# A change to a kernel

A Trainium2 kernel in raw Bass. Each change is traced through the code before it is run; then its result is given, and at the end why.

## The inputs

From the reference program:

~~~python
D_MODEL = 1024
BATCH = 1
SEQ = 256
DEPTH = 1
GRID_W = 64
CTX_LEN = 256
HEAD_DIM = 64
N_Q_HEADS = 8
N_KV_HEADS = 2
Q_PER_KV = N_Q_HEADS // N_KV_HEADS
ATTN_WIDTH = N_Q_HEADS * HEAD_DIM
KV_WIDTH = N_KV_HEADS * HEAD_DIM
WINDOW = 128
BLOCK = 128
ROPE_BASE = 10000.0
ROPE_PAIRS = HEAD_DIM // 4
CONV_WIDTH = D_MODEL // 2
CONV_K = 3
PEER_HEADS = 8
PEER_KEY_DIM = 256
PEER_N_KEYS = 128
PEER_N_EXPERTS = PEER_N_KEYS * PEER_N_KEYS
PEER_TOPK = 16
PEER_CHUNK = 128
N_MOD = 6
EPS = 1e-6
NEG_INF = -1e30
PROJ_SIZES = (ATTN_WIDTH, KV_WIDTH, KV_WIDTH, CONV_WIDTH, CONV_WIDTH, CONV_WIDTH, D_MODEL, D_MODEL)
PROJ_WIDTH = sum(PROJ_SIZES)
PROJ_SPLITS = tuple(int(s) for s in np.cumsum(PROJ_SIZES)[:-1])
KV_START = ATTN_WIDTH
KV_END = ATTN_WIDTH + 2 * KV_WIDTH
CHUNK = 64
N_META = 16
Q_BLOCK = 128
MLA_HEADS = 8
MLA_Q_RANK = 384
MLA_KV_RANK = 256
MLA_NOPE = 128
MLA_ROPE = 64
MLA_V = 128
ROPE_HALF = MLA_ROPE // 2
ROPE_THETA = 10000.0
GLA_HEADS = 4
GLA_DV = D_MODEL
def setup_inputs(seed=0):
    out = dict(first_inputs(seed))
    for name, value in second_inputs(seed + 1).items():
        if name != "x":
            out[name + "_2"] = value
    return out
def setup_inputs(seed=0):
    import zlib
    import numpy as np
    out = dict(_drawn_inputs(seed))
    spreads = {}
    factors = {'attn_sink': 5.771,
     'mla_q_norm_2': 8.0,
     'mla_kv_norm_2': 7.13,
     'qn_nope_2': 8.0,
     'qn_pe_2': 8.0,
     'kn_nope_2': 8.0,
     'kn_pe_2': 8.0,
     'gla_norm_2': 30.064,
     'gla_b_a_2': 3.889,
     'norm_ffn_2': 8.0}
    for name, (base, spread) in spreads.items():
        noise = np.random.default_rng([zlib.crc32(name.encode()), seed]).standard_normal(out[name].shape)
        drawn = base * np.exp(spread * noise) if base else spread * noise
        out[name] = jnp.asarray(drawn.astype(out[name].dtype))
    for name, factor in factors.items():
        out[name] = (out[name] * factor).astype(out[name].dtype)
    return out
~~~

## The kernel

This version passes the check below. Parts that the changes do not touch are left out, as marked.

~~~python
import math
import numpy as np
import concourse.bass as bass
from concourse import mybir
F32 = mybir.dt.float32
F32R = mybir.dt.float32r
U32 = mybir.dt.uint32
ALU = mybir.AluOpType
ACT = mybir.ActivationFunctionType
AX_X = mybir.AxisListType.X
P = 128
D = 1024
KD = D // P
T = 256
NT = T // P
CTX = 256
META = 16
TM = T + META
EPS = 1e-6
NEG = -1.0e30
HEAD = 64
# ... lines 22 to 29 left out
UNIT = KD * P
HALF = UNIT // 2
HLRING = 4
# ... lines 33 to 42 left out
B_STAT = (3, 7)
# ... lines 44 to 66 left out
    at, n = {}, 0
# ... lines 68 to 111 left out
    at, n = unit_table()
# ... lines 113 to 124 left out
    at, n = {}, 0
    for key, size in table:
        at[key] = (n, size)
# ... lines 128 to 145 left out
        first = i % (2 * half) < half
# ... lines 147 to 157 left out
    place = np.where((i % HEAD < 32)[:, None], pos[None, :] // 64, pos[None, :] % 64).astype(f32)
# ... lines 159 to 163 left out
    first = {"rot": rotation(16), "cos": np.cos(angle), "sin": np.sin(angle),
             "mask": mask.transpose(1, 0, 2).reshape(P, -1)}
# ... lines 166 to 186 left out
    def __init__(self, unit, ready, pairs, rows, cols, engine, take):
        self.unit, self.ready, self.pairs, self.rows, self.cols = unit, ready, pairs, rows, cols
        self.engine, self.take = engine, take
        self.start, self.stop = True, True
        self.each = ()
        self.split = None
def build(nc, stream, xc, metaT, vectors, common, consts1, consts2, keys1, keys2, w_a2, out):
    units, n_units = unit_table()
    top = [(nc.sbuf_base + 31) // 32 * 8]
    def place(name, shape, dtype=F32, at=None):
        size = math.prod(shape[1:])
        where = top[0] if at is None else at
        t = nc.alloc_sbuf_tensor_at(name, shape, dtype, offset=4 * where)
        if at is None:
            top[0] += (size + 7) // 8 * 8
        return t, where
    ring, ring_at = place("ring", [P, RING, UNIT])
    ring_lo, _ = place("ring_lo", [P, RING, UNIT], F32R, at=ring_at)
    resid, _ = place("resid", [P, KD, T])
    s_area, s_at = place("s_area", [P, NT * HEADS * 2 * P])
    arena, arena_base = place("arena", [P, P * T])
    gbuf, gbuf_at = place("gbuf", [P, 10240])
    keybuf, _ = place("keybuf", [P, 2 * P])
    tmpbuf, _ = place("tmpbuf", [P, 2 * P])
    zeros, _ = place("zeros", [P, ZEROS])
    place("late_rest", [P, 4 * P])
    hl, _ = place("hl", [P, HLRING, 2, HALF], F32R, at=gbuf_at)
    hsplit, _ = place("hsplit", [P, 2, KD, T], F32R, at=gbuf_at + 2 * HLRING * HALF)
    csplit, _ = place("csplit", [P, CRING, 2, T], F32R, at=gbuf_at + 2 * HLRING * HALF)
    vec_at, n_vec = offsets(VECS)
    con_at, n_con = offsets(CONSTS)
    vec, _ = place("vec", [P, n_vec])
    con, _ = place("con", [P, n_con])
    mod, _ = place("mod", [P, 48, 2])
    scale1, _ = place("scale1", [P, KD, 2])
    scale2, _ = place("scale2", [P, KD])
    small, _ = place("small", [P, 32])
    half_gate, _ = place("half_gate", [P, KD])
    twice_w, _ = place("twice_w", [P, 2, KD])
    onesbuf, _ = place("onesbuf", [P, P])
    topbuf, _ = place("topbuf", [P, 2, TOPK])
    gring, _ = place("gring", [P, GATE_RING, P])
    assert top[0] * 4 <= nc.sbuf_usable_end, (top[0] * 4, nc.sbuf_usable_end)
    def v_(name, i=0, n=1):
        a = vec_at[name][0] + i
        return vec[:, a:a + n]
# ... lines 233 to 235 left out
    ident, blk64, iota, ones = c_("ident"), c_("blk64"), c_("iota"), onesbuf[:, :]
    class Space:
        def __init__(self, tensor, size):
            self.t, self.n, self.at = tensor, size, 0
# ... lines 240 to 251 left out
    ps = nc.alloc_psum_tensor("ps", [P, 8, 512], F32)
    sems = {}
    def S(name):
        if name not in sems:
            sems[name] = nc.alloc_semaphore(name)
        return sems[name]
# ... lines 258 to 263 left out
    for unit in range(n_units):
# ... lines 265 to 276 left out
    sq1 = A1.take(KD, T + CTX)
# ... lines 278 to 283 left out
    sga, sgv, mixed = A1.take(KD, T), A1.take(KD, T), A1.take(KD, T)
# ... lines 285 to 292 left out
    G1.at = 3 * 2 * HALF
    rs1 = G1.take(2, 512)
# ... lines 295 to 303 left out
    hin, n2, sq2 = named("hin", KD, TM), named("n2", KD, TM), named("sq2", KD, TM)
# ... lines 305 to 315 left out
    G2.at = 2 * HLRING * HALF - 2 * TM
# ... lines 317 to 346 left out
    whi_early, _ = place("whi_early", [P, WHI, UNIT], F32R, at=s_at)
    whi_a, _ = place("whi_a", [P, 1, UNIT], F32R, at=gbuf_at + whi_first)
    whi_b, _ = place("whi_b", [P, 2, UNIT], F32R, at=gbuf_at + whi_rest)
    assert hin.shape[1] * TM >= 4 * GLA_HEADS * P and P == T // 2
    def over(first, *sizes):
        at = arena_at(first)
# ... lines 353 to 374 left out
    q_area = arena[:, P * T - 16 * T:]
# ... lines 376 to 383 left out
    K.at = (K.at + 7) // 8 * 8
    picks_pos, _ = place("picks_pos", [P, 64], U32, at=gbuf_at + K.at)
    picks_key, _ = place("picks_key", [P, 2, 64], U32, at=gbuf_at + K.at + 64)
    picks_at, _ = place("picks_at", [P, 2, 64], U32, at=gbuf_at + K.at + 192)
    K.take(320)
    late, _ = place("late", [P, LATE, P], at=gbuf_at + K.at)
# ... lines 390 to 396 left out
    tiles = []
    taken = {"act": 0, "dve": 0}
    group_of = {}
    def tile(group, unit, ready, pairs, rows, cols, engine, take):
        t = Tile(unit, ready, pairs, rows, cols, engine, take)
        if engine:
            taken[engine] += 1
        t.n, t.seq, t.bank = len(tiles), taken.get(engine, 0), len(tiles) % NPROJ
        tiles.append(t)
        group_of.setdefault(group, []).append(t.n)
    def std_pairs(unit, rhs, k=KD, at=0):
        return [(slot(unit)[:, at + i * P:at + (i + 1) * P], rhs[:, i]) for i in range(k)]
    split_units, split_words, split_first = [], [], []
    split_at = {}
    SPLIT_LEAD = 2
# ... lines 412 to 417 stand in the diff
        p = place_of[unit]
        return ring_lo[:, p, :] if p < RING else s_lo[:, p - RING, :]
    def split_h1(kind, eng):
        if kind == "act":
            eng.copy(h1_parts[:, 0, :, :], h1[:, :, 0:T]).then_inc(S("h1_hi"), 1)
# ... lines 423 to 433 left out
    def split_tile(group, unit, ready, hi, lo, cols, engine, take, k=KD, at=0, words=UNIT):
        if unit not in split_units:
            split_units.append(unit)
# ... lines 437 to 443 stand in the diff
        j = split_units.index(unit)
        low = low_of(unit)
# ... lines 446 to 451 left out
    def split_weights(kind, eng, j):
        u, n = split_units[j], split_words[j]
        if kind == "act":
# ... lines 455 to 458 left out
            eng.copy(whi(j)[:, 0:n], slot(u)[:, 0:n]).then_inc(S("w_hi"), 1)
# ... lines 460 to 475 left out
    def take_times(dst, other, scalar=None):
# ... lines 477 to 482 left out
    for i, u in enumerate(units["mod_row"]):
        group, pair = i // 4, i % 4
# ... lines 485 to 532 left out
        for _ in range((0, 2, 2, 1)[j]):
# ... lines 534 to 562 left out
            tile("fill1", u, None, pairs, P, T, "dve", take_copy(gc_b[:, i, :]))
        elif i < 8:
            tile("fill1", u, None, pairs, P, T, "dve", conv_take(i - 4))
        elif i < 12:
            tile("fill1", u, None, pairs, P, T, "dve", take_times(cg_b[:, i - 8, :], conv_b[:, i - 8, :]))
        elif i < 20:
            split_tile("fill1", u, ("h1_split", 1), *h1_two, T, "act", take_gate(sga[:, i - 12, :]))
        else:
            split_tile("fill1", u, ("h1_split", 1), *h1_two, T, "act", take_gate(sgv[:, i - 20, :]))
# ... lines 572 to 578 left out
            mod_tile("fill1")
# ... lines 580 to 592 left out
    for i, u in enumerate(units["attn_out"]):
        weigh_here(MODS_OUT["attn_out"][i])
        for s in range(2):
# ... lines 596 to 605 stand in the diff
            mod_tile("out1")
    assert weighed[0] == len(mod_tile_of) == 32
    mixed_taken = taken["dve"]
    def resid_take(n, scalar):
        def f(kind, eng, src):
            dst = resid[:, n, :]
            if scalar is None:
                return eng.scalar_tensor_tensor(dst, src, 0.5, dst, ALU.mult, ALU.add)
# ... lines 614 to 621 stand in the diff
    token_root = small[:, 26:28]
    def group2(key, dst, ready, rhs, n, engine="act", k=KD, per=1, make=take_copy, width=None):
        for i, u in enumerate(units[key]):
            for s in range(per):
# ... lines 626 to 630 left out
    def group3(key, dst, ready, parts, n, k=KD, per=1, make=take_copy):
# ... lines 632 to 656 left out
    for half, u in enumerate(units["ukv_v"]):
# ... lines 658 to 689 left out
        split_tile("w_out", u, None, mixed2_hi, mixed2_lo, T, "dve", resid_take(n, None))
    tiles[group_of["w_out"][0]].each = ("mixed2_split",)
    mixed2_first = tiles[group_of["wo_gla"][0]].seq
    conv_taken = max(tiles[n].seq for n in group_of["fill1"] if tiles[n].engine == "dve" and tiles[n].cols == T)
# ... lines 694 to 698 left out
    def chain(ins, eng):
        key = "dve_chain" if eng is dve_eng[0] else "act_chain"
        chained[key] = chained.get(key, 0) + 1
        ins.then_inc(S(key), 1)
        eng.wait_ge(S(key), chained[key])
    dve_eng = [None]
    def passes(pe, out_ap, w, m, start, stop):
        pe.matmul(out_ap, w[0], m[0], start=start, stop=False)
        pe.matmul(out_ap, w[1], m[0], start=False, stop=False)
        return pe.matmul(out_ap, w[0], m[1], start=False, stop=stop)
# ... lines 709 to 731 left out
    def take_tiles(kind, eng, numbers):
        for n in numbers:
            t = tiles[n]
            for m in weigh_at.get(n, ()):
                weigh_mod(kind, eng, m)
            if n == fill_at[FILL_SPLIT - SPLIT_LEAD - 1]:
                split_h1(kind, eng)
            for j in split_at.get(n, ()):
                split_weights(kind, eng, j)
            if t.engine == kind:
                eng.wait_ge(S("tile_done"), n + 1)
                t.take(kind, eng, ps[0:t.rows, t.bank, 0:t.cols]).then_inc(S("taken_" + kind), 1)
# ... lines 744 to 775 left out
    norm_count = [0, 0, 0]
    TWICE_ID = 2
    class Norm:
        def __init__(self, src, squares, n, cols, groups, lhs, width, root, ready, gain, dst=None, done=None, apply=None, fill=None,
                     each=None, done_each=None, before_square=None, beside=None):
# ... lines 781 to 804 left out
        def act(self, eng):
            self.act_squares(eng)
            self.act_roots(eng)
# ... lines 808 to 895 left out
    EARLY = 3
    def early_hi(act, b, half, table="wq"):
        unit, h = units[f"{table}{b}"][0] + half // 2, halves(b, table) + half
# ... lines 899 to 903 left out
    def early_lo(dve, b, half, table="wq"):
        unit, h = units[f"{table}{b}"][0] + half // 2, halves(b, table) + half
        dve.wait_ge(S("split_hi"), h + 1)
        dve.tensor_tensor(hl[:, h % HLRING, 1, :], slot(unit)[:, half % 2 * HALF:(half % 2 + 1) * HALF],
                          hl[:, h % HLRING, 0, :].bitcast(F32), ALU.subtract).then_inc(S("split_lo"), 1)
    def before_square(b):
        def f(act, k):
            if k == KD - 2:
                early_hi(act, b, 0)
                early_hi(act, b, 1)
            if k == KD - 1:
                early_hi(act, b, 2)
        return f
    ENTER_LAG = 2
    def enter_peer(b, gain):
        def f(dve, root):
            for k in range(KD + ENTER_LAG):
# ... lines 921 to 927 left out
                hi, lo = hsplit[:, 0, j, :].bitcast(F32), hsplit[:, 1, j, :]
# ... lines 929 to 934 left out
    def enter_act(act, b):
        for k in range(KD):
            act.wait_ge(S("peer_in"), (b - 1) * KD + k + 1)
            if b == 1:
                ins = act.activation(hsplit[:, 0, k, :], h_full[:, k, :], ACT.Identity, bias=mod[:, 24 + k, 0:1])
            else:
                ins = act.copy(hsplit[:, 0, k, :], h_full[:, k, :])
            ins.then_inc(S("hsplit_hi"), 1)
    class NormX:
        def __init__(self):
            norm_count[0] += 1
            norm_count[1] += 1
            norm_count[2] += 1
            self.root = rs1[:, 0, :]
        def act(self, act):
            for part in range(2):
                k = slice(part * KD // 2, (part + 1) * KD // 2)
                act.wait_ge(S(f"x_loaded{part}"), 16)
                act.activation(sq1[:, k, :], xin[:, k, :], ACT.Square).then_inc(S("x_squared"), 1)
            act.wait_ge(S("norm_inverted"), 1)
            act.sqrt(self.root, self.root).then_inc(S("norm_rooted"), 1)
        def dve_presum(self, dve):
# ... lines 957 to 961 left out
            dve.tensor_tensor(sq1[:, 0, :], sq1[:, 0, :], sq1[:, KD // 2, :], ALU.add).then_inc(S("norm_squared"), 1)
        def pe(self, pe):
            pe.wait_ge(S("ones_ready"), 1)
            pe.wait_ge(S("norm_squared"), 1)
            pe.matmul(ps[:, B_STAT[0], :], ones, sq1[:, 0, :], start=True, stop=True).then_inc(S("norm_summed"), 1)
        def dve(self, dve):
            dve.wait_ge(S("norm_summed"), 1)
            chain(dve.tensor_scalar(self.root, ps[:, B_STAT[0], :], 1.0 / D, EPS, ALU.mult, ALU.add), dve)
            dve.reciprocal(self.root, self.root).then_inc(S("norm_inverted"), 1)
            dve.wait_ge(S("norm_rooted"), 1)
            apply_h1(dve, self.root)
    norm_x = NormX()
    def pe_turn_row(pe, g):
        pe.wait_ge(S("mod_row_taken"), g + 1)
        for n in range(4 * g, 4 * g + 4):
# ... lines 977 to 984 stand in the diff
            norm_count[0] += 2
            norm_count[1] += 2
            norm_count[2] += KD + 1
            self.both = rs2[:, self.g0 % 2, 0:TM]
            self.once = once_root
        def weights_dve(self, dve):
            g = v_("final", 0, KD)
            chain(dve.tensor_tensor(twice_w[:, 0, :], g, g, ALU.mult), dve)
            dve.tensor_scalar(twice_w[:, 0, :], twice_w[:, 0, :], EPS, None, ALU.add).then_inc(S("twice_squared"), 1)
            dve.tensor_tensor(twice_w[:, 1, :], g, v_("norm_mix", 0, KD), ALU.mult)
        def weights_act(self, act):
            act.wait_ge(S("twice_squared"), 1)
            act.sqrt(twice_w[:, 0, :], twice_w[:, 0, :]).then_inc(S("twice_ready"), 1)
        def act(self, act):
# ... lines 999 to 1001 left out
            for k in range(KD):
                act.wait_ge(S("peer_out"), k + 1)
                act.activation(sq2[:, k, 0:T], resid[:, k, :], ACT.Square, scale=twice_w[:, 0, k:k + 1])\
                   .then_inc(S("norm_squared"), 1)
# ... lines 1006 to 1022 left out
        def pe(self, pe):
            pe.wait_ge(S("peer_out"), B_STAT[self.g0 % 2] + 1)
            for k in range(KD):
                pe.wait_ge(S("norm_squared"), self.s0 + k + 1)
                mm = pe.matmul(ps[:, B_STAT[self.g0 % 2], 0:TM], ones, sq2[:, k, :], start=(k == 0), stop=(k == KD - 1))
            mm.then_inc(S("norm_summed"), 1)
            pe.wait_ge(S("norm_squared"), self.s0 + KD + 1)
            for k in range(KD):
                mm = pe.matmul(ps[:, B_STAT[(self.g0 + 1) % 2], 0:T], ones, hin[:, k, 0:T], start=(k == 0), stop=(k == KD - 1))
            mm.then_inc(S("norm_summed"), 1)
# ... lines 1033 to 1048 left out
            dve.tensor_scalar(once, once_sums[:, 0:T], 1.0 / D, EPS, ALU.mult, ALU.add).then_inc(S("norm_inverted"), 1)
# ... lines 1050 to 1069 left out
    class NormGla:
        def __init__(self):
            self.id, self.g0, self.s0 = norm_count
            self.r0 = self.g0 - 1
            norm_count[0] += 1
            norm_count[1] += 2
            norm_count[2] += 2
        def act(self, act):
# ... lines 1078 to 1082 left out
            for n in range(2):
                act.wait_ge(S("norm_summed"), self.g0 + n + 1)
                act.activation(gla_root[:, n, :], ps[:, B_STAT[(self.g0 + n) % 2], :], ACT.Ln, scale=1.0 / 256,
                               bias=eps).then_inc(S("norm_inverted"), 1)
# ... lines 1087 to 1089 left out
        def pe(self, pe):
            for n in range(2):
                pe.wait_ge(S("norm_squared"), self.s0 + n + 1)
                for h in range(2):
                    for i in range(2):
                        mm = pe.matmul(ps[:, B_STAT[(self.g0 + n) % 2], h * T:(h + 1) * T], ones,
                                       hin[:, 4 * n + 2 * h + i, 0:T], start=(i == 0), stop=(i == 1))
                mm.then_inc(S("norm_summed"), 1)
# ... lines 1098 to 1101 left out
        def dve_apply(self, dve):
            for k in range(KD + 2):
                if k < KD:
                    if k % 4 == 0:
                        dve.wait_ge(S("norm_rooted"), self.r0 + k // 4 + 1)
                    root = gla_root[:, k // 4, k // 2 % 2 * T:(k // 2 % 2 + 1) * T]
                    dve.scalar_tensor_tensor(og_n[:, k, :], og_n[:, k, :], v_("gla_norm", k % 2), root, ALU.mult, ALU.mult)\
                       .then_inc(S("og_scaled"), 1)
                if k >= 2:
                    dve.wait_ge(S("og_hi"), k - 1)
                    dve.tensor_tensor(og_lo[:, k - 2, :], og_n[:, k - 2, :], og_hi[:, k - 2, :].bitcast(F32), ALU.subtract)\
# ... lines 1113 to 1178 stand in the diff
            self.items = items
            self.taken = taken
# ... lines 1181 to 1215 left out
        def pe(self, eng):
            for i in range(len(self.items)):
                self.pe_item(eng, i)
        def dve(self, eng):
            for i in range(len(self.items)):
                self.dve_item(eng, i)
# ... lines 1222 to 1230 left out
    class Attention:
        def __init__(self, items, n_keys, key_tiles, scale, probs, pt, fill, ready, outs, step=None, parts=None):
# ... lines 1233 to 1318 left out
        def dve_part(self, eng, x):
            raw, hi, lo = self.parts
            eng.wait_ge(S("attn2_hi"), x + 1)
            eng.tensor_tensor(lo[:, x, :], raw[:, x, :], hi[:, x, :].bitcast(F32), ALU.subtract).then_inc(S("attn2_split"), 1)
# ... lines 1323 to 1431 left out
        act.activation(lb, lb, ACT.Exp, scale=-1.0).then_inc(S("gla_e"), 1)
        act.wait_ge(S("gla_e"), 1)
        act.activation(lb, lb, ACT.Ln, bias=1.0).then_inc(S("gla_log"), 1)
# ... lines 1435 to 1478 left out
        src = ps[:, GLA_BANK, :].rearrange("p (h i) -> p h i", h=GLA_HEADS)
# ... lines 1480 to 1482 left out
        ins = dve.tensor_tensor(atmp, src, mask, ALU.mult)
# ... lines 1484 to 1504 left out
    def pe_gla_out(pe):
# ... lines 1506 to 1528 left out
        for t in range(NT):
            for h in range(GLA_HEADS):
                for e in range(2):
                    x = h * 2 + e
                    bank = [[4, 5], [6, 3]][t][x // 4]
# ... lines 1534 to 1538 left out
    def dve_gla_state(dve):
        for n in range(2):
            take_tiles("dve", dve, group_of["wo_mla"][n:n + 1])
            dve.wait_ge(S("gla_state"), n + 1)
            for h in range(GLA_HEADS):
                bank = 3 if h < 2 else 7
# ... lines 1545 to 1552 left out
    def act_gla_out(act):
# ... lines 1554 to 1560 left out
        for m in range(4):
            t, half = m // 2, m % 2
            bank = [[4, 5], [6, 3]][t][half]
# ... lines 1564 to 1569 left out
    UB = 4
# ... lines 1571 to 1578 left out
    NQ = 16
    BEFORE = {"wq": 0, "u": NQ, "v": NQ + P}
    PER_BLOCK = NQ + 2 * P
    def halves(b, table):
        return ((b - 1) * PER_BLOCK + BEFORE[table]) * 2
    def banks_freed(b, table):
        return (b - 1) * (NQ + P + 4) + BEFORE[table]
    def peer_pe_scores(pe, b):
        pe.wait_ge(S("u_bank_free"), banks_freed(b, "u") + 4)
        pe.wait_ge(S(f"keys_loaded{b}"), 16)
        for t in range(NT):
            for j in range(16):
                bank = (4 if t == 0 else 0) + j // 4
# ... lines 1592 to 1595 left out
    def peer_act_scores(act, b):
        for m in range(8):
# ... lines 1598 to 1613 stand in the diff
            eng.wait_ge(S(arrival(unit)[0]), i * (16 * per // RING) + arrival(unit)[1])
        for half in range(2):
            hslot = (h0 + half) % HLRING
            raw = slot(unit)[:, half * HALF:(half + 1) * HALF]
            if kind == "pe":
                eng.wait_ge(S("split_hi"), i * 2 * per + (h0 + half + 1))
                eng.wait_ge(S("split_lo"), i * 2 * per + (h0 + half + 1))
# ... lines 1621 to 1632 stand in the diff
                eng.copy(hl[:, hslot, 0, :], raw).then_inc(S("split_hi"), 1)
            if kind == "dve" and 2 * s + half >= ready:
                eng.wait_ge(S("split_hi"), i * 2 * per + (h0 + half + 1))
                eng.tensor_tensor(hl[:, hslot, 1, :], raw, hl[:, hslot, 0, :].bitcast(F32), ALU.subtract)\
# ... lines 1637 to 1648 stand in the diff
        eng.wait_ge(S("split_used"), i * 2 * per + (halves(b, table) + HLRING * b + 2 * s + 2))
        dst, func = (acts, ACT.Gelu) if table == "u" else (q_area, ACT.Copy)
        eng.activation(dst[:, ds(i * (per * T) + s * T, T)], ps[:, s % 4, 0:T], func).then_inc(S("u_bank_free"), 1)
# ... lines 1652 to 1654 left out
        at = slice(q * TOPK, q * TOPK + 8)
# ... lines 1656 to 1741 left out
    def pe_turn(pe, b):
        pe.wait_ge(S("experts_chosen"), b)
        late = gates[:, 2:4, :].rearrange("p a b -> p (a b)")
        for c, rows in enumerate((chosen[:, 0, :], chosen[:, 1, :], late)):
            mm = pe.transpose(ps[:, 4, c * P:(c + 1) * P], rows, ident)
        mm.then_inc(S("experts_turned"), 1)
# ... lines 1748 to 1782 left out
        at = g * PER_GROUP
# ... lines 1784 to 1834 left out
    def ds(a, n):
        return bass.ds(a, n) if not isinstance(a, int) else slice(a, a + n)
    def multiply(dve, b, i, s):
        at = s % GATE_RING
# ... lines 1839 to 1841 left out
    def v_loop(kind, eng, b):
# ... lines 1843 to 1870 left out
        def body(i, first, last):
            for s in range(UB):
# ... lines 1873 to 1875 left out
                unit = v_first + s
# ... lines 1877 to 1881 left out
                for half in range(2):
# ... lines 1883 to 1902 left out
                    if kind == "pe":
# ... lines 1904 to 1911 left out
                        mm.then_inc(S("split_used"), 1)
# ... lines 1913 to 1929 left out
        body(N_IT - 1, False, True)
# ... lines 1931 to 1953 stand in the diff
        u_loop("pe", pe, b, 1, TURN_UNIT // UB)
        for s in range(TURN_UNIT // UB * UB, P):
            u_unit("pe", pe, b, 0, s)
# ... lines 1957 to 1961 left out
        pe.wait_ge(S("u_bank_free"), banks_freed(b + 1, "wq"))
# ... lines 1963 to 1988 stand in the diff
        exp_at = {(i * ROUND_SLOTS + ITEMS * ITEM_SLOTS) // 2 + EXP_LAG: i for i in range(ROUNDS)}
        for s in range(FIRST_STEP):
            u_unit("act", act, b, 0, s, first=True, ready=HLRING)
# ... lines 1992 to 1995 left out
        first = groups_of(0)
# ... lines 1997 to 2001 left out
        for step in range(STEPS):
# ... lines 2003 to 2011 left out
            take_unit(act, b, 0, s)
        v_loop("act", act, b)
# ... lines 2014 to 2038 stand in the diff
            if i < ROUNDS and step < ITEMS * ITEM_SLOTS:
                topk_part(dve, i, *divmod(step, ITEM_SLOTS))
            elif i < ROUNDS:
# ... lines 2042 to 2046 left out
        first = groups_of(0)
# ... lines 2048 to 2080 left out
    def dve_part(dve, ready, raw, hi, lo, done):
        dve.wait_ge(S(ready), 1)
        dve.tensor_tensor(lo[:, :, :], raw, hi[:, :, :].bitcast(F32), ALU.subtract).then_inc(S(done), 1)
# ... lines 2084 to 2087 left out
    with nc.Block() as block:
# ... lines 2089 to 2155 left out
        def _(pool):
            pool.memset(ones, 1.0).then_inc(S("ones_ready"), 1)
            pool.memset(eps, EPS).then_inc(S("eps_ready"), 1)
# ... lines 2159 to 2163 left out
        def _(act):
# ... lines 2165 to 2174 left out
            twice.weights_act(act)
            act_h1_context(act)
# ... lines 2177 to 2183 stand in the diff
            act.wait_ge(S("peer_out"), 1)
# ... lines 2185 to 2226 left out
            for n in range(KD):
                take_tiles("act", act, group_of["wo_gla"][n:n + 1])
                act.wait_ge(S("taken_dve"), mixed2_first + n)
                act.copy(mixed2_hi[:, n, :], mixed2[:, n, :]).then_inc(S("mixed2_hi"), 1)
# ... lines 2231 to 2235 left out
        def _(dve):
# ... lines 2237 to 2243 left out
            for n, numbers in enumerate(kvq_steps):
# ... lines 2245 to 2247 left out
                if n == KVQ_LAG:
                    dve.tensor_copy(k_rot[:, T:T + CTX], k_raw[:, T:T + CTX]).then_inc(S("rope1_ready"), 1)
# ... lines 2250 to 2262 stand in the diff
            split_weights("dve", dve, first_in + 1)
            for g in ("ckv", "kpe", "gq"):
                take_tiles("dve", dve, group_of[g])
# ... lines 2266 to 2293 left out
            take_tiles("dve", dve, group_of["wo_mla"][7:])
            for n in range(KD):
                take_tiles("dve", dve, group_of["wo_gla"][n:n + 1])
# ... lines 2297 to 2313 stand in the diff
            pe.wait_ge(S("ones_ready"), 1)
            pe.wait_ge(S("zeros_ready"), 1)
# ... lines 2316 to 2327 left out
            pe.wait_ge(S("rope1_ready"), 2)
            att1.pe(pe)
# ... lines 2330 to 2336 stand in the diff
                pe_tiles(pe, group_of[g])
            norm_cq.pe(pe)
# ... lines 2339 to 2362 left out
            pe_tiles(pe, group_of["w_out"])
# ... lines 2364 to 2383 left out
~~~

## The check

Each version is built for the chip and then run in the instruction-level simulator with its race detector on. The run must end, and the outputs must be finite and agree with the reference within bounds. A version can fail by a data race, a semaphore race, a deadlock, NaN or inf, wrong values, a read of memory that it has not written, or a refusal by the build. The simulator fills memory that was never written with NaN and refuses most reads of bytes that still belong to an earlier tile.

## Change 1, to the kernel above

~~~diff
--- before.py
+++ after.py
@@ -412,6 +412,9 @@
     s_lo, _ = place("s_lo", [P, FRONT_RING - RING, UNIT], F32R, at=s_at)
     whi_front, _ = place("whi_front", [P, 3, UNIT], F32R, at=arena_base + KD * (T + CTX))
     h1_parts, _ = place("h1_parts", [P, 2, KD, T], F32R, at=arena_base)
+    mixed_parts, _ = place("mixed_parts", [P, 2, KD, T], F32R, at=arena_base)
+    RAW = T + 4
+    shifted_raw, _ = place("shifted_raw", [P, 2, KD, RAW], F32R, at=arena_base + 2 * KD * (T + CTX))
     FILL_SPLIT = 12
     fill_at = []
     def low_of(unit):
@@ -437,7 +440,9 @@
             split_words.append(words)
             split_first.append(len(tiles))
             j = len(split_units) - 1
-            if j < SPLIT_LEAD:
+            if unit in units["mix_out"][:SPLIT_LEAD]:
+                split_at.setdefault(conv_tiles[2 * (j - len(units["fill1"]) + FILL_SPLIT) - 4], []).append(j)
+            elif j < SPLIT_LEAD:
                 split_at.setdefault(fill_at[FILL_SPLIT - SPLIT_LEAD + j], []).append(j)
             elif unit not in (units["ckv"][0], units["ckv"][1], units["wo_mla"][0], units["wo_mla"][1]):
                 split_at.setdefault(split_first[j - SPLIT_LEAD], []).append(j)
@@ -596,10 +601,12 @@
             tile("out1", u, ("attn_out_ready", 4), std_pairs(u, attn1, 4, at=s * 4 * P), P, T, "dve", ao_take(2 * i + s))
         if i:
             mod_tile("out1")
+    conv_tiles = []
     for i, u in enumerate(units["conv_out"]):
         weigh_here(MODS_OUT["conv_out"][i])
         for s in range(2):
             n = 2 * i + s
+            conv_tiles.append(len(tiles))
             tile("out1", u, ("taken_dve", "conv"), std_pairs(u, cg_b, 4, at=s * 4 * P), P, T, "dve",
                  add_take(mixed[:, n, :], sgv[:, n, :], cprod[:, n % 2, :]))
         while len(mod_tile_of) < weighed[0] - (i < 2):
@@ -614,8 +621,9 @@
             return eng.scalar_tensor_tensor(dst, src, scalar(n), dst, ALU.mult, ALU.add)
         return f
     for n, u in enumerate(units["mix_out"]):
-        tile("out1", u, ("taken_dve", mixed_taken), std_pairs(u, mixed), P, T, "dve",
-             resid_take(n, lambda n: half_gate[:, n:n + 1]))
+        split_tile("out1", u, None, mixed_parts[:, 0, :, :], mixed_parts[:, 1, :, :], T, "dve",
+                   resid_take(n, lambda n: half_gate[:, n:n + 1]))
+    tiles[group_of["out1"][-KD]].each = ("mixed1_split",)
     h_full = gbuf[:, 8192:10240].rearrange("p (k t) -> p k t", k=KD)
     raw_split, _ = place("raw_split", [P, 2, KD, T], F32R, at=s_at)
     ffn_root = n2[:, 0, 0:T]
@@ -977,8 +985,111 @@
             mm = pe.transpose(ps[:, MOD_BANKS[0], 2 * n:2 * n + 2], mod_row[0:2, n * P:(n + 1) * P], ident[0:2, 0:2])
         mm.then_inc(S("mod_turned"), 1)
     out1_taken = tiles[group_of["out1"][-1]].seq
-    norm_h2 = Norm(resid[:, :, :], sq1, KD, T, [list(range(KD))], ones, D, rs1, [], None,
-                   apply=enter_peer(1, lambda k: scale2[:, k:k + 1]), before_square=before_square(1), each=lambda k: ("taken_dve", out1_taken - KD + k + 1))
+    class Entry:
+        BANK = B_STAT[1]
+        def __init__(self, b, raw, squares, root, rms, gain, group, last):
+            self.b, self.raw, self.squares, self.root, self.rms = b, raw, squares, root, rms
+            self.gain, self.tiles, self.last = gain, group_of[group][-KD:], last
+            self.shift = (lambda k: mod[:, 24 + k, 0:1]) if b == 1 else None
+            self.id, self.g0, self.s0 = norm_count
+            self.r0 = self.g0 - (1 if self.id > TWICE_ID else 0)
+            for i in range(3):
+                norm_count[i] += 1
+            self.early = before_square(b)
+            self.done = (b - 1) * KD
+            self.free = [tiles[n].bank for n in self.tiles][-2]
+        def act_shift(self, act):
+            act.wait_ge(S("scale2_ready"), 1)
+            act.copy(self.raw[:, 0, :, T:], mod[:, 24:32, 0:1].broadcast_to([P, KD, RAW - T])).then_inc(S("shift_hi"), 1)
+        def dve_shift(self, dve):
+            dve.wait_ge(S("shift_hi"), 1)
+            dve.tensor_tensor(self.raw[:, 1, :, T:], mod[:, 24:32, 0:1].broadcast_to([P, KD, RAW - T]),
+                              self.raw[:, 0, :, T:].bitcast(F32), ALU.subtract)
+        def act(self, act):
+            for k in range(KD):
+                take_tiles("act", act, self.tiles[k + 1:k + 2])
+                self.early(act, k)
+                act.wait_ge(S("taken_dve"), self.last - KD + k + 1)
+                if k >= KD - 2:
+                    first = 3 if self.b == 1 else 1
+                    act.drain().then_inc(S("u_bank_free"), first if k == KD - 2 else 4 - first)
+                act.activation(self.raw[:, 0, k, 0:T], resid[:, k, :], ACT.Copy, scale=self.gain(k)).then_inc(S("raw_hi"), 1)
+                act.activation(self.squares[:, k, 0:T], resid[:, k, :], ACT.Square).then_inc(S("entry_squared"), 1)
+        def dve_part(self, dve, k):
+            dve.wait_ge(S("raw_hi"), self.done + k + 1)
+            dve.scalar_tensor_tensor(self.raw[:, 1, k, 0:T], resid[:, k, :], self.gain(k),
+                                     self.raw[:, 0, k, 0:T].bitcast(F32), ALU.mult, ALU.subtract).then_inc(S("raw_ready"), 1)
+        def dve_sum(self, dve, k):
+            dve.wait_ge(S("entry_squared"), self.done + k + 1)
+            if k == 0:
+                return
+            total = self.squares[:, 0, 0:T]
+            ins = dve.tensor_tensor(total, total, self.squares[:, k, 0:T], ALU.add)
+            if k == KD - 1:
+                ins.then_inc(S("norm_squared"), 1)
+            else:
+                chain(ins, dve)
+        def dve_tiles(self, dve):
+            for k in range(KD):
+                take_tiles("dve", dve, self.tiles[k:k + 1])
+                if k:
+                    self.dve_part(dve, k - 1)
+                    self.dve_sum(dve, k - 1)
+                if k == KD - 2:
+                    early_lo(dve, self.b, 0)
+                    early_lo(dve, self.b, 1)
+            self.dve_part(dve, KD - 1)
+            early_lo(dve, self.b, 2)
+            self.dve_sum(dve, KD - 1)
+        def pe_sum(self, pe):
+            pe.wait_ge(S("norm_squared"), self.s0 + 1)
+            pe.matmul(ps[:, self.BANK, 0:T], ones, self.squares[:, 0, 0:T], start=True, stop=True).then_inc(S("norm_summed"), 1)
+        def dve_invert(self, dve):
+            dve.wait_ge(S("norm_summed"), self.g0 + 1)
+            ins = dve.tensor_scalar(self.rms, ps[:, self.BANK, 0:T], 1.0 / D, EPS, ALU.mult, ALU.add)
+            if self.b == 2:
+                chain(ins, dve)
+                ins = dve.reciprocal(self.root, self.rms)
+            ins.then_inc(S("norm_inverted"), 1)
+        def act_root(self, act):
+            act.wait_ge(S("norm_inverted"), self.g0 + 1)
+            r = self.rms if self.b == 1 else self.root
+            act.sqrt(r, r).then_inc(S("norm_rooted"), 1)
+        def dve_scale(self, dve, k):
+            if k == 0:
+                dve.wait_ge(S("norm_rooted"), self.r0 + 1)
+                if self.b == 1:
+                    chain(dve.reciprocal(self.root, self.rms), dve)
+            dve.scalar_tensor_tensor(h_full[:, k, :], resid[:, k, :], self.gain(k), self.root, ALU.mult, ALU.mult)\
+               .then_inc(S("peer_in"), 1)
+        def act_high(self, act, k):
+            act.wait_ge(S("peer_in"), self.done + k + 1)
+            if self.shift:
+                ins = act.activation(hsplit[:, 0, k, :], h_full[:, k, :], ACT.Identity, bias=self.shift(k))
+            else:
+                ins = act.copy(hsplit[:, 0, k, :], h_full[:, k, :])
+            ins.then_inc(S("hsplit_hi"), 1)
+        def dve_low(self, dve, k):
+            dve.wait_ge(S("hsplit_hi"), self.done + k + 1)
+            hi, lo = hsplit[:, 0, k, :].bitcast(F32), hsplit[:, 1, k, :]
+            if self.shift:
+                ins = dve.scalar_tensor_tensor(lo, h_full[:, k, :], self.shift(k), hi, ALU.add, ALU.subtract)
+            else:
+                ins = dve.tensor_tensor(lo, h_full[:, k, :], hi, ALU.subtract)
+            ins.then_inc(S("hsplit_ready"), 1)
+        def pe_turn(self, pe):
+            pe.wait_ge(S("peer_in"), self.done + KD)
+            for t in range(NT):
+                mm = pe.matmul(ps[:, self.BANK, t:t + 1], self.root[:, t * P:(t + 1) * P], ident[:, 0:1], start=True, stop=True)
+            mm.then_inc(S("root_turned"), 1)
+        def dve_keep(self, dve):
+            dve.wait_ge(S("root_turned"), self.b)
+            dve.tensor_copy(token_root, ps[:, self.BANK, 0:NT]).then_inc(S("root_kept"), 1)
+    q1_at = 3 * KD * (T + CTX)
+    squares1 = arena[:, q1_at + 256:q1_at + 256 + KD * T].rearrange("p (k t) -> p k t", k=KD)
+    rms1 = arena[:, q1_at + 256 + KD * T:q1_at + 512 + KD * T]
+    root1 = arena[:, q1_at + 512 + KD * T:q1_at + 768 + KD * T]
+    norm_h2 = Entry(1, shifted_raw, squares1, root1, rms1, lambda k: scale2[:, k:k + 1], "out1", out1_taken)
     class Twice:
         def __init__(self):
             self.id, self.g0, self.s0 = norm_count
@@ -1113,66 +1224,8 @@
                        .then_inc(S("og_split"), 1)
     norm_gla = NormGla()
     ffn_taken = tiles[group_of["w_out"][-1]].seq
-    class NormFfn:
-        BANK = B_STAT[1]
-        def __init__(self):
-            self.id, self.g0, self.s0 = norm_count
-            self.r0 = self.g0 - 1
-            self.early = before_square(2)
-        def act(self, act):
-            for k in range(KD):
-                take_tiles("act", act, group_of["w_out"][k + 1:k + 2])
-                self.early(act, k)
-                act.wait_ge(S("taken_dve"), ffn_taken - KD + k + 1)
-                if k >= KD - 2:
-                    act.drain().then_inc(S("u_bank_free"), 1 if k == KD - 2 else 3)
-                act.activation(raw_split[:, 0, k, :], resid[:, k, :], ACT.Copy, scale=v_("norm_ffn", k))\
-                   .then_inc(S("raw_hi"), 1)
-                act.activation(sq2[:, k, 0:T], resid[:, k, :], ACT.Square).then_inc(S("ffn_squared"), 1)
-        def dve_part(self, dve, k):
-            dve.wait_ge(S("raw_hi"), k + 1)
-            dve.scalar_tensor_tensor(raw_split[:, 1, k, :], resid[:, k, :], v_("norm_ffn", k),
-                                     raw_split[:, 0, k, :].bitcast(F32), ALU.mult, ALU.subtract).then_inc(S("raw_ready"), 1)
-        def dve_sum(self, dve, k):
-            dve.wait_ge(S("ffn_squared"), k + 1)
-            if k == 0:
-                return
-            ins = dve.tensor_tensor(sq2[:, 0, 0:T], sq2[:, 0, 0:T], sq2[:, k, 0:T], ALU.add)
-            if k == KD - 1:
-                ins.then_inc(S("norm_squared"), 1)
-            else:
-                chain(ins, dve)
-        def pe_sum(self, pe):
-            pe.wait_ge(S("norm_squared"), self.s0 + 1)
-            pe.matmul(ps[:, self.BANK, 0:T], ones, sq2[:, 0, 0:T], start=True, stop=True).then_inc(S("norm_summed"), 1)
-        def dve_invert(self, dve):
-            dve.wait_ge(S("norm_summed"), self.g0 + 1)
-            chain(dve.tensor_scalar(ffn_root, ps[:, self.BANK, 0:T], 1.0 / D, EPS, ALU.mult, ALU.add), dve)
-            dve.reciprocal(ffn_root, ffn_root).then_inc(S("norm_inverted"), 1)
-        def act_root(self, act):
-            act.wait_ge(S("norm_inverted"), self.g0 + 1)
-            act.sqrt(ffn_root, ffn_root).then_inc(S("norm_rooted"), 1)
-        def dve_scale(self, dve, k):
-            if k == 0:
-                dve.wait_ge(S("norm_rooted"), self.r0 + 1)
-            dve.scalar_tensor_tensor(h_full[:, k, :], resid[:, k, :], v_("norm_ffn", k), ffn_root, ALU.mult, ALU.mult)\
-               .then_inc(S("peer_in"), 1)
-        def act_high(self, act, k):
-            act.wait_ge(S("peer_in"), KD + k + 1)
-            act.copy(hsplit[:, 0, k, :], h_full[:, k, :]).then_inc(S("hsplit_hi"), 1)
-        def dve_low(self, dve, k):
-            dve.wait_ge(S("hsplit_hi"), KD + k + 1)
-            dve.tensor_tensor(hsplit[:, 1, k, :], h_full[:, k, :], hsplit[:, 0, k, :].bitcast(F32), ALU.subtract)\
-               .then_inc(S("hsplit_ready"), 1)
-        def pe_turn(self, pe):
-            pe.wait_ge(S("norm_rooted"), self.r0 + 1)
-            for t in range(NT):
-                mm = pe.matmul(ps[:, self.BANK, t:t + 1], ffn_root[:, t * P:(t + 1) * P], ident[:, 0:1], start=True, stop=True)
-            mm.then_inc(S("root_turned"), 1)
-        def dve_keep(self, dve):
-            dve.wait_ge(S("root_turned"), 1)
-            dve.tensor_copy(token_root, ps[:, self.BANK, 0:NT]).then_inc(S("root_kept"), 1)
-    norm_ffn = NormFfn()
+    norm_ffn = Entry(2, raw_split, sq2, ffn_root, ffn_root, lambda k: v_("norm_ffn", k), "w_out", ffn_taken)
+    entries = {1: norm_h2, 2: norm_ffn}
     rope_count = [0]
     class Rope:
         def __init__(self, items, n, rot, cos, sin, ready, tmp, done, taken=None):
@@ -1598,16 +1651,13 @@
             t, n = m // 4, m % 4
             act.wait_ge(S("peer_scored"), (b - 1) * 8 + m + 1)
             dst, src = s_area[:, t * 2048 + n * 512:t * 2048 + (n + 1) * 512], ps[:, (4 if t == 0 else 0) + n, :]
-            if b == 2:
-                ins = act.activation(dst, src, ACT.Copy, scale=token_root[:, t:t + 1])
-            else:
-                ins = act.copy(dst, src)
-            ins.then_inc(S("peer_s_copied"), 1)
+            act.activation(dst, src, ACT.Copy, scale=token_root[:, t:t + 1]).then_inc(S("peer_s_copied"), 1)
     def u_unit(kind, eng, b, i, s, per=4, extra=None, first=False, table="u", ready=0, take=True):
         unit = units[f"{table}{b}"][0] + s
         h0 = halves(b, table) + 2 * s
-        raw_in = b == 2 and table == "wq"
-        moving = raw_split if raw_in else hsplit
+        raw_in = table == "wq"
+        moving = entries[b].raw if raw_in else hsplit
+        cols = RAW if raw_in and b == 1 else T
         if kind == "pe":
             eng.wait_ge(S("u_bank_free"), i * per + (banks_freed(b, table) + s + 1))
         if kind == "act":
@@ -1621,12 +1671,12 @@
                 for n in range(KD // 2):
                     k = half * KD // 2 + n
                     if first and raw_in:
-                        eng.wait_ge(S("raw_ready"), k + 1)
+                        eng.wait_ge(S("raw_ready"), (b - 1) * KD + k + 1)
                     elif first:
                         eng.wait_ge(S("hsplit_ready"), (b - 1) * KD + k + 1)
                     w = [hl[:, hslot, x, n * P:(n + 1) * P] for x in range(2)]
                     m = [moving[:, x, k, :] for x in range(2)]
-                    mm = passes(eng, ps[:, s % 4, 0:T], w, m, k == 0, k == KD - 1)
+                    mm = passes(eng, ps[:, u_bank(b, s, table), 0:cols], w, m, k == 0, k == KD - 1)
                 mm.then_inc(S("split_used"), 1)
             if kind == "act" and 2 * s + half >= ready:
                 eng.wait_ge(S("split_used"), i * 2 * per + (h0 + half + HLRING * b - HLRING + 1))
@@ -1637,12 +1687,22 @@
                    .then_inc(S("split_lo"), 1)
             if kind == "dve" and extra:
                 extra(2 * s + half)
-        if kind == "act" and take and not (first and s < 2):
+        if kind == "act" and take and not (first and s < 2) and not (raw_in and b == 1):
             take_unit(eng, b, i, s - 2, per, table)
+        if kind == "dve" and raw_in and b == 1 and not (first and s < 2):
+            take_query(eng, i, s - 2, per)
     def u_loop(kind, eng, b, it0, it1, table="u"):
         with eng.Fori(it0, it1) as i:
             for s in range(UB):
                 u_unit(kind, eng, b, i, s, table=table)
+    def u_bank(b, s, table):
+        return (s + 1) % 4 if b == 1 and table == "wq" else s % 4
+    def take_query(dve, i, s, per=4):
+        dve.wait_ge(S("norm_rooted"), norm_h2.r0 + 1)
+        dve.wait_ge(S("split_used"), i * 2 * per + (halves(1, "wq") + HLRING + 2 * s + 2))
+        bank = u_bank(1, s, "wq")
+        dve.scalar_tensor_tensor(q_area[:, ds(i * (per * T) + s * T, T)], norm_h2.rms, ps[:, bank, T:T + 1],
+                                 ps[:, bank, 0:T], ALU.mult, ALU.add).then_inc(S("u_bank_free"), 1)
     def load_gelu(act, b):
         act.activation(small[:, 15 + b:16 + b], v_("sink"), ACT.Gelu)
     def take_unit(eng, b, i, s, per=4, table="u"):
@@ -1931,23 +1991,16 @@
         if kind == "pe":
             last_banks(eng)
     def peer_pe(pe, b):
-        if b == 2:
-            pe.drain().then_inc(S("split_used"), HLRING - EARLY)
+        pe.drain().then_inc(S("split_used"), HLRING - EARLY)
         u_unit("pe", pe, b, 0, 0, first=True, table="wq")
-        if b == 1:
-            pe.wait_ge(S("peer_in"), KD)
-            pe.drain().then_inc(S("split_used"), HLRING - EARLY)
-        else:
-            norm_ffn.pe_sum(pe)
+        entries[b].pe_sum(pe)
         for s in range(1, UB):
             u_unit("pe", pe, b, 0, s, table="wq")
         u_loop("pe", pe, b, 1, NQ // UB, table="wq")
-        if b == 2:
-            norm_ffn.pe_turn(pe)
-            pe.wait_ge(S("root_kept"), 1)
+        entries[b].pe_turn(pe)
+        pe.wait_ge(S("root_kept"), b)
         peer_pe_scores(pe, b)
-        if b == 2:
-            pe.wait_ge(S("hsplit_ready"), 2 * KD)
+        pe.wait_ge(S("hsplit_ready"), b * KD)
         for s in range(UB):
             pe.wait_ge(S("peer_s_copied"), 8 * (b - 1) + 5 + s)
             u_unit("pe", pe, b, 0, s)
@@ -1963,26 +2016,22 @@
         pe.wait_ge(S("late_kept"), base(b + 1))
         v_loop("pe", pe, b)
     def peer_act(act, b):
-        if b == 1:
-            act.drain().then_inc(S("u_bank_free"), 4)
-            enter_act(act, b)
         for s in range(UB):
             u_unit("act", act, b, 0, s, first=True, table="wq", ready=EARLY)
-            if b == 2 and s == 2:
-                norm_ffn.act_root(act)
-        it = 1
-        if b == 2:
-            for s in range(UB):
-                u_unit("act", act, b, it, s, table="wq")
-                for k in (2 * s, 2 * s + 1):
-                    norm_ffn.act_high(act, k)
-            it += 1
-        u_loop("act", act, b, it, NQ // UB, table="wq")
+            if s == 2:
+                entries[b].act_root(act)
+        for s in range(UB):
+            u_unit("act", act, b, 1, s, table="wq")
+            for k in (2 * s, 2 * s + 1):
+                entries[b].act_high(act, k)
+        u_loop("act", act, b, 2, NQ // UB, table="wq")
         early_hi(act, b, 0, "u")
         early_hi(act, b, 1, "u")
-        take_unit(act, b, NQ // UB, -2, table="wq")
+        if b == 2:
+            take_unit(act, b, NQ // UB, -2, table="wq")
         early_hi(act, b, 2, "u")
-        take_unit(act, b, NQ // UB, -1, table="wq")
+        if b == 2:
+            take_unit(act, b, NQ // UB, -1, table="wq")
         early_hi(act, b, 3, "u")
         peer_act_scores(act, b)
         load_gelu(act, b)
@@ -2014,25 +2063,27 @@
     def peer_dve(dve, b):
         def entered(n):
             if n == EARLY:
-                norm_ffn.dve_invert(dve)
+                entries[b].dve_invert(dve)
         def scaled(n):
-            norm_ffn.dve_scale(dve, n)
+            entries[b].dve_scale(dve, n)
             if n >= 2:
-                norm_ffn.dve_low(dve, n - 2)
+                entries[b].dve_low(dve, n - 2)
         for s in range(UB):
-            u_unit("dve", dve, b, 0, s, table="wq", ready=EARLY, extra=entered if b == 2 else None)
-        it = 1
-        if b == 2:
-            for s in range(UB):
-                u_unit("dve", dve, b, it, s, table="wq", extra=scaled)
-            for k in (KD - 2, KD - 1):
-                norm_ffn.dve_low(dve, k)
-            it += 1
-        u_loop("dve", dve, b, it, NQ // UB, table="wq")
-        if b == 2:
-            norm_ffn.dve_keep(dve)
-        for half in range(HLRING):
-            early_lo(dve, b, half, "u")
+            u_unit("dve", dve, b, 0, s, first=True, table="wq", ready=EARLY, extra=entered)
+        for s in range(UB):
+            u_unit("dve", dve, b, 1, s, table="wq", extra=scaled)
+        for k in (KD - 2, KD - 1):
+            entries[b].dve_low(dve, k)
+        u_loop("dve", dve, b, 2, NQ // UB, table="wq")
+        early_lo(dve, b, 0, "u")
+        early_lo(dve, b, 1, "u")
+        if b == 1:
+            take_query(dve, NQ // UB, -2)
+        early_lo(dve, b, 2, "u")
+        if b == 1:
+            take_query(dve, NQ // UB, -1)
+        entries[b].dve_keep(dve)
+        early_lo(dve, b, 3, "u")
         dve.wait_ge(S("peer_s_copied"), 8 * b)
         def between(n):
             i, step = divmod(n, ROUND_SLOTS)
@@ -2177,7 +2228,15 @@
             act.dma_start(resid[:, :, :], xc[:, :, 0:T].rearrange("k p t -> p k t")).then_inc(S("resid_loaded"), 16)
             take_tiles("act", act, group_of["kvq1"])
             att1.act(act)
-            take_tiles("act", act, group_of["out1"])
+            take_tiles("act", act, group_of["out1"][:-KD - 2 * KD // 2])
+            for n in group_of["out1"][-KD - 2 * KD // 2:-KD]:
+                take_tiles("act", act, [n])
+                if n in conv_tiles:
+                    k = conv_tiles.index(n)
+                    act.wait_ge(S("taken_dve"), tiles[n].seq)
+                    act.copy(mixed_parts[:, 0, k, :], mixed[:, k, :]).then_inc(S("mixed1_hi"), 1)
+            norm_h2.act_shift(act)
+            take_tiles("act", act, group_of["out1"][-KD:-KD + 1])
             norm_h2.act(act)
             act.dma_start(keys_area, keys1).then_inc(S("keys_loaded1"), 16)
             peer_act(act, 1)
@@ -2250,13 +2309,19 @@
             att1.dve(dve)
             chain(dve.tensor_scalar(half_gate[:, :], mod[:, 16:24, 0], 0.5, None, ALU.mult), dve)
             dve.wait_ge(S("resid_loaded"), 16)
-            take_tiles("dve", dve, group_of["out1"][:-1])
-            early_lo(dve, 1, 0)
-            early_lo(dve, 1, 1)
-            take_tiles("dve", dve, group_of["out1"][-1:])
-            early_lo(dve, 1, 2)
-            chain(dve.scalar_tensor_tensor(scale2[:, :], mod[:, 32:40, 0], 1.0, v_("norm2", 0, 8), ALU.add, ALU.mult), dve)
-            norm_h2.dve(dve)
+            def mixed_low(k):
+                dve.wait_ge(S("mixed1_hi"), k + 1)
+                dve.tensor_tensor(mixed_parts[:, 1, k, :], mixed[:, k, :], mixed_parts[:, 0, k, :].bitcast(F32),
+                                  ALU.subtract).then_inc(S("mixed1_split"), 1)
+            for n in group_of["out1"][:-KD]:
+                take_tiles("dve", dve, [n])
+                if n in conv_tiles[1:]:
+                    mixed_low(conv_tiles.index(n) - 1)
+            mixed_low(KD - 1)
+            dve.scalar_tensor_tensor(scale2[:, :], mod[:, 32:40, 0], 1.0, v_("norm2", 0, 8), ALU.add, ALU.mult)\
+               .then_inc(S("scale2_ready"), 1)
+            norm_h2.dve_shift(dve)
+            norm_h2.dve_tiles(dve)
             peer_dve(dve, 1)
             twice.dve(dve)
             split_weights("dve", dve, first_in)
@@ -2297,17 +2362,7 @@
                 if n:
                     dve_part_mixed(dve, n - 1)
             dve_part_mixed(dve, KD - 1)
-            for k in range(KD):
-                take_tiles("dve", dve, group_of["w_out"][k:k + 1])
-                if k:
-                    norm_ffn.dve_part(dve, k - 1)
-                    norm_ffn.dve_sum(dve, k - 1)
-                if k == KD - 2:
-                    early_lo(dve, 2, 0)
-                    early_lo(dve, 2, 1)
-            norm_ffn.dve_part(dve, KD - 1)
-            early_lo(dve, 2, 2)
-            norm_ffn.dve_sum(dve, KD - 1)
+            norm_ffn.dve_tiles(dve)
             peer_dve(dve, 2)
         @block.tensor
         def _(pe):
@@ -2330,7 +2385,6 @@
             pe_tiles(pe, group_of["out1"][:-KD])
             pe.drain().then_inc(S("split_used"), EARLY)
             pe_tiles(pe, group_of["out1"][-KD:])
-            norm_h2.pe(pe)
             peer_pe(pe, 1)
             twice.pe(pe)
             for g in ("cq", "ckv", "kpe", "gq"):
~~~

### Trace

1. Hunks in order.
- Placement: adds `mixed_parts` over arena words 0..4096 and `shifted_raw` (2*8*260 words) from word 8192.
- `split_tile`: the first two `mix_out` units get their weight split at `conv_tiles[...]`.
- Tile list: `conv_tiles` records the eight conv tiles; the `mix_out` tiles become split tiles, the first of them with `each = ("mixed1_split",)`.
- `Entry` replaces `NormFfn` and the old `Norm` of block 1. It uses bank 7, `squares1`, `rms1`, `root1`, and the semaphores `raw_hi`, `entry_squared`, `raw_ready`, `shift_hi`.
- Scores: the scaling by `token_root` now serves both blocks.
- `u_unit`: 260 columns and rotated banks for block 1; `take_query` on the vector queue.
- `peer_pe`, `peer_act`, `peer_dve`: one path for both blocks.
- Scalar queue: `out1` is walked in slices, with a `mixed1_hi` copy after each conv tile met.
- Vector queue: `mixed_low`, `scale2_ready`, `dve_shift`, `dve_tiles`. Tensor queue: `norm_h2.pe` is removed.

2. Placement. With KD=8 and T=CTX=256, `shifted_raw` covers 8192..12352. `q1_at` is 12288, so `squares1` is 12544..14592, `rms1` 14592..14848 and `root1` 14848..15104. `q_area` starts at 32768-4096=28672. The new buffers do not overlap one another or `q_area`, and all are aliases, so no space is added. `mixed_parts` reuses the words of `h1_parts`, whose readers on the tensor queue are `fill1` tiles; the tensor queue passes those before any conv tile, and the copy waits for a conv take. The older arena tenants are in left-out lines.

3. Split index. For `mix_out[0]`, j equals the count of earlier split units. If `fill1` supplies all of them, that is `len(units["fill1"]) - 12`, so the index is -4; for `mix_out[1]` it is -2. Both are valid in a list of eight. `conv_tiles` exists before the first `mix_out` call, and earlier calls fail the membership test first. The function `whi` is left out, so its slots cannot be checked.

4. Algebra of block 1. The wanted query is root*W·(x*scale2) + W·shift. `take_query` forms `rms * ps[:, bank, T:T+1] + ps[:, bank, 0:T]`, and the score copy multiplies by `token_root`, turned from `root` = 1/`rms`. The product is the wanted one. Operands: `rms` in SBUF, one tensor input in PSUM, one pointer scalar in PSUM. The Trainium skill's page "PSUM — Partial Sum Buffer" allows one PSUM tensor input and does not count pointer scalars. 260 fp32 columns are 1040 bytes, inside a 2 KiB bank.

5. Bank credits. `Entry.act` adds 3 to `u_bank_free` at k=6 and 1 at k=7. The units s=0..3 use banks 1, 2, 3, 0 and wait 1, 2, 3, 4, so bank 0 waits for the last credit. Sixteen `take_query` calls give 4+16=20, and `peer_pe_scores` wants `banks_freed(1,"u")+4` = 20. The counts agree.

6. Could `take_query(0)` lock up? It runs at the end of vector unit s=2 and waits for `norm_rooted`. The scalar queue roots after its unit s=2, needing `norm_inverted`, issued by the vector queue at half 3 in unit s=1. `pe_sum` follows tensor unit 0, which needs its bank credit, the early halves and `raw_ready`. No cycle appears there.

7. Shift columns. `act_shift` waits `scale2_ready`; `dve_shift` waits `shift_hi`. The low columns carry no increment, but the tensor queue waits for `raw_ready`, raised later by the same vector queue. This holds.

8. The `mixed` split: do the two queues count alike? The vector queue walks all of `group_of["out1"][:-KD]` and calls `mixed_low(conv_tiles.index(n) - 1)` for each of `conv_tiles[1:]`, then `mixed_low(KD - 1)`. Each waits `S("mixed1_hi") >= k + 1`, so the last wait wants 8.

The scalar queue copies only for n in `group_of["out1"][-KD - 2 * KD // 2:-KD]`. Precedence gives -8 - (16//2) = -16, so the slice is `[-16:-8]`: exactly eight tiles. Eight copies need those eight to be all the conv tiles.

9. What stands between the conv tiles? After each pair, the conv loop runs `while len(mod_tile_of) < weighed[0] - (i < 2):`, and its body follows in a left-out line; the matching line in the attention loop is `mod_tile("out1")`. These mod tiles belong to group `out1`. `weigh_here(MODS_OUT["conv_out"][i])` adds work in this loop, and the assertion `weighed[0] == len(mod_tile_of) == 32` right after means whatever is weighed here is turned into tiles here. The allowance `(i < 2)` also carries a backlog to be flushed at i=2. The values of `MODS_OUT` are left out; with any nonzero entry here, or a backlog, at least one mod tile lies between or after the conv tiles. The test `if n in conv_tiles` also presumes other tiles.

10. Run with one mod tile. The eight slots before `mix_out` hold c1..c7 and one mod tile; c0 falls into the first slice, which has no copy. The scalar queue increments `mixed1_hi` on c1..c7 only, seven times. On the vector queue, by the counts alone, `mixed_low(0)` after c1 gets value 1 (from c1's copy); its high words for k=0 were never copied. A middle trip, `mixed_low(3)` after c4, gets 4. `mixed_low(6)` after c7 gets 7. `mixed_low(7)` wants 8 and never gets it.

11. Run with two mod tiles. The slice starts at c2. `mixed_low(0)` after c1 waits for 1; the first increment needs `S("taken_dve") >= tiles[c2].seq`, and c2 is taken by the vector queue after `mixed_low(0)`. That is a cycle. More mod tiles make it the same cycle.

12. Consequence. With the vector queue stopped, `scale2_ready` never fires, the scalar queue stops in `act_shift` (or earlier, on `taken_dve`), and the tensor queue stops at the latest in the first `mix_out` tile on `mixed1_split`. No printed line supplies the missing increment; `mixed1_hi` is raised in one place.

13. Weighing. Bank credits, query algebra and root order close. The slice of eight against a group with mod tiles between the conv tiles leaves a wait unmet on every schedule, and no finite wrong output can appear first. The uncertainty is the hidden `MODS_OUT["conv_out"]`: if all zero with no backlog, this part would work. The forecast is a deadlock at the `mixed1_hi` wait.

Verdict before the run: it deadlocks (chance of passing: 24 in 100).

### Result

The version deadlocked.

~~~text
DeadlockException: Deadlock detected!
simulate(): machine quiescent with 26 timeline(s) still parked — deadlock:
  Core 0: ACT waits for DVE, DVE waits for ACT.
  The program has branches, so an instruction said to be still to come may never run.
  Core 0: ACT is stuck at I-2190 (TensorCopy, kernel.py:2237): taken_dve (Sem150) is 50 and must be >= 53. DVE I-6352 (TensorScalarPtr, kernel.py:502) would ad
~~~

## Trying a fix

Step 11 found this cycle. ACT, in the copy at line 2237, needs `taken_dve` 53 and sees 50; DVE, whose later instruction I-6352 would raise it, waits for ACT, likely in `mixed_low(0)`. The scalar walk must meet all eight `conv_tiles`.

~~~diff
--- before.py
+++ after.py
@@ -2229,6 +2229,5 @@
             take_tiles("act", act, group_of["kvq1"])
             att1.act(act)
-            take_tiles("act", act, group_of["out1"][:-KD - 2 * KD // 2])
-            for n in group_of["out1"][-KD - 2 * KD // 2:-KD]:
+            for n in group_of["out1"][:-KD]:
                 take_tiles("act", act, [n])
                 if n in conv_tiles:
~~~

Both queues now walk `group_of["out1"][:-KD]`, so `mixed1_hi` rises eight times, each time before the vector queue waits for it. `mixed_low(k)` follows the take of the next conv tile, while the copy needs only the take of tile k, so no cycle remains there. The risk is a fault hidden behind it: older tenants of the arena words, the unprinted `whi` slots, or a bank handover in `Entry`, none of which has run yet. Chance of passing: 60 in 100.

The patched version passed the check.

The run confirms that no `mixed1_hi` wait blocks now and that the placements and bank handover named as risks pass the check; the patched version was not run on a chip. The forecast's "each time before the vector queue waits for it" is too strong: the vector queue may wait first, as the increment stays reachable. Its sentence that `mixed_low(k)` follows the take of the next conv tile does not hold for k = 7: `mixed_low(7)` follows the take of the last conv tile itself, which is all that its copy needs. The patch cures the fault, adds only the copies' own waits for the conv tiles skipped before, and gives up no part of the change.

## Why change 1 failed

Every `mixed1_hi` wait needs an increment that the scalar queue can reach without a vector take behind that wait. The rule comes from the code: `mixed_low(k)` stands before the next tile of the vector queue's walk. Before the change the scalar queue passed `out1` in one `take_tiles` call and made no copy of `mixed`, so no slice had to match the conv tiles. Two engine queues waiting on each other's semaphores would hang a chip as well (not run).

The trace in hindsight. The forecast before the change's run was right. Steps 8, 9 and 11 decided it, and step 11 fits the message: the first copy needs a conv tile beyond the one after which `mixed_low(0)` waits. The scalar queue's place in the message excludes step 10's supposed case of one mod tile, where by the `mixed1_hi` counts alone the vector queue would go on to `mixed_low(7)`. One detail of step 9 is false: the body of the conv loop's `while` is not left out; it is the printed line `mod_tile("out1")` just before the assertion. Step 9 still rested on the left-out `MODS_OUT` values; the result and the patched version settle that the eight slots are not the eight conv tiles. Step 12 left open where the scalar queue stops; the message shows the earlier place, on `taken_dve`. Where the tensor queue stops rests on left-out lines and is still unshown.

To carry over. When a change makes one queue pick tiles by a fixed slice from the end of a shared list, and another queue waits once per tile of a kind, check what else was appended between or after those tiles, and that each wait's increment can be reached without anything that the waiter does only after that wait.
